# A change to a kernel

A Trainium2 kernel in Tile. Each change is traced through the code before it is run; then its result is given, and at the end why.

## The inputs

From the reference program:

~~~python
D_MODEL = 1024
BATCH = 1
SEQ = 256
DEPTH = 2
DEC_BATCH = 8
DEC_SEQ = 1
PAST_LEN = 1024
PAGE_SIZE = 128
HEAD_DIM = 64
ATT_WIDTH = D_MODEL // 2
N_HEADS = ATT_WIDTH // HEAD_DIM
N_KV = 2
HG = N_HEADS // N_KV
CMP_BLOCK = 32
CMP_STRIDE = 16
CMP_HID = 128
SLC_BLOCK = 64
N_SEL = 16
WINDOW = 512
Q_BLOCK = 128
FORCE_BONUS = 1e6
SSM_INNER = D_MODEL - ATT_WIDTH
SSM_HEAD_DIM = 64
SSM_HEADS = SSM_INNER // SSM_HEAD_DIM
SSM_GROUPS = 2
D_STATE = 64
SSM_CONV = 4
SSM_CHUNK = 128
CONV_DIM = SSM_INNER + 2 * SSM_GROUPS * D_STATE
D_FF = 2816
FFN_CONV = 3
IN_DIM = ATT_WIDTH + 6 * N_KV * HEAD_DIM + 3 * N_HEADS + SSM_INNER + CONV_DIM + SSM_HEADS
EPS = 1e-6
NEG = -1e30
BIG_POS = 2 ** 30
SCALE = HEAD_DIM ** -0.5
kernel_name = 'nsa_mamba2_hymba_convffn_decode_step'
_first_inputs = setup_inputs
_narrow_inputs = setup_inputs
~~~

The reference program's inputs, by name, type and shape:

~~~text
x_prompt: float32 [1, 256, 1024]
x_sample: float32 [8, 1, 1024]
cache_cmp_k: float32 [2, 80, 128, 2, 64]
cache_cmp_v: float32 [2, 80, 128, 2, 64]
cache_slc_k: float32 [2, 80, 128, 2, 64]
cache_slc_v: float32 [2, 80, 128, 2, 64]
state_win_k: float32 [2, 8, 512, 2, 64]
state_win_v: float32 [2, 8, 512, 2, 64]
state_ssm: float32 [2, 8, 8, 64, 64]
state_ssm_conv: float32 [2, 8, 3, 768]
state_ffn_conv: float32 [2, 8, 2, 2816]
page_table: int32 [8, 8]
c_prompt: float32 [1, 1024]
c_sample: float32 [8, 1024]
ada_w: float32 [2, 1024, 6144]
ada_b: float32 [2, 6144]
norm1_g: float32 [2, 1024]
norm2_g: float32 [2, 1024]
w_in: float32 [2, 1024, 2592]
cmpk_w1: float32 [2, 32, 64, 128]
cmpk_b1: float32 [2, 128]
cmpk_w2: float32 [2, 128, 64]
cmpv_w1: float32 [2, 32, 64, 128]
cmpv_b1: float32 [2, 128]
cmpv_w2: float32 [2, 128, 64]
ssm_conv_w: float32 [2, 4, 768]
ssm_conv_b: float32 [2, 768]
dt_bias: float32 [2, 8]
a_log: float32 [2, 8]
d_skip: float32 [2, 8]
ssm_norm_g: float32 [2, 512]
w_out: float32 [2, 1024, 1024]
ffn_w_up: float32 [2, 1024, 5632]
ffn_conv_w: float32 [2, 3, 2816]
ffn_conv_b: float32 [2, 2816]
ffn_w_down: float32 [2, 2816, 1024]
final_g: float32 [1024]
~~~

## The kernel

This version passes the check below. Parts that the changes do not touch are left out, as marked.

~~~python
from contextlib import ExitStack
import numpy as np
import concourse.bass as bass
import concourse.tile as tile
from concourse import mybir
from concourse._compat import with_exitstack
F32 = mybir.dt.float32
F32R = mybir.dt.float32r
I32 = mybir.dt.int32
AF = mybir.ActivationFunctionType
OP = mybir.AluOpType
AX = mybir.AxisListType
ET = mybir.EngineType
NL = 2
D = 1024
TP = 256
NS = 8
T = TP + NS
KC = 8
NFF = 22
PAST = 1024
NPG = 8
NPOOL = 80
NCMP = 63
EPS = 1e-6
TINY = 1.1754943508222875e-38
GELU_C = 0.7978845608028654
CONST_W = {}
from itertools import chain
ADA_BUFS = {"cmp": 3, "att": 2, "ffn": 4}
def _const_array():
    parts = []
    def add(name, a):
        a = np.asarray(a, np.float32)
        b = np.zeros((128, a.shape[1]), np.float32)
        b[:a.shape[0]] = a
        CONST_W[name] = (sum(x.shape[1] for x in parts), b.shape[1])
        parts.append(b)
    i = np.arange(128)
    slopes = 2.0 ** -(np.arange(8) + 1.0)
    r = i
    c4, rr = r // 32, r % 32
    live = rr < 16
    sp, h = rr // 8, rr % 8
    g = h // 4
    smp = 2 * c4 + sp
    slope = np.where(live, slopes[h], 0.0)
    add("ident", np.eye(128))
# ... lines 49 to 52 left out
    same = (smp[:, None] == smp[None, :]) & (g[:, None] == g[None, :]) & live[:, None] & live[None, :]
    add("two", np.eye(2).reshape(1, 4).repeat(128, 0))
    add("same", same)
    q, k = i[:, None], i[None, :]
# ... lines 57 to 76 left out
    add("gmask", gm)
    add("rmask", np.stack([live & (sp == s) for s in range(2)], 1))
    sel = np.zeros((8, 128))
    sel[smp[live], i[live]] = 1.0
# ... lines 81 to 83 left out
    add("sum4", np.tile(np.eye(32), (4, 1)))
    add("iota", np.broadcast_to(np.arange(16.0), (128, 16)))
    return np.concatenate(parts, 1)
CONSTS = _const_array()
@with_exitstack
def decode_step(ctx, tc, I, O):
    nc = tc.nc
    pinned = set()
    class Pinned:
        def __init__(self, name, engine):
            self.name, self.engine = name, engine
        def __getattr__(self, op):
            f = getattr(self.engine, op)
            def emit(*a, **k):
                ins = f(*a, **k)
                if self.name in pinned:
                    tc.keep_in_program_order(ins)
                return ins
            return emit
    V, S, G, PE = [Pinned(*z) for z in (("DVE", nc.vector), ("ACT", nc.scalar), ("POOL", nc.gpsimd), ("PE", nc.tensor))]
    P = ctx.enter_context(tc.tile_pool(name="sb", bufs=1))
    PS = ctx.enter_context(tc.tile_pool(name="ps", bufs=1, space=bass.MemoryType.PSUM))
    uid = [0]
    pools = [P]
    pools_names = ["sb"]
    def begin(name):
        c = tc.tile_pool(name=name, bufs=1, reuse_waits="tile")
        pools.append(c.__enter__())
        pools_names.append(name)
        return c
    def end(c):
        pools.pop()
        pools_names.pop()
        c.__exit__(None, None, None)
    def sb(shape, tag, bufs=1, dt=F32, pool=None):
        uid[0] += 1
        return (pool or P).tile([128] + list(shape), dt, tag=tag, bufs=bufs, name=f"{tag}_{uid[0]}")
    def ps(tag, bufs):
        uid[0] += 1
        return PS.tile([128, 512], F32, tag=tag, bufs=bufs, name=f"ps{tag}_{uid[0]}")
    def at():
        return ps("at", BANKS[0])
    def mm():
        return ps("mm", BANKS[1])
    def sx():
        return ps("at", BANKS[0])
    def fl():
        return ps("fl", 1)
    def s1(n=288):
        return sb([n], "s1", 6)
    def ph(shape, tag, bufs=1, dt=F32):
        return sb(shape, tag, bufs, dt, pools[-1])
    def small(shape, bufs=1, tag=None):
        return sb(shape, tag, bufs, F32, pools[-1])
    load = Pinned("SP", nc.sync).dma_start
    store = nc.gpsimd.dma_start
    cst = sb([CONSTS.shape[1]], "cst")
    K = {n: cst[:, o:o + w] for n, (o, w) in CONST_W.items()}
    ident, ones = K["ident"], K["one"].to_broadcast([128, 128])
    pt = P.tile([1, NS * NPG], I32, name="pt", tag="pt")
    load(pt, I["pt"])
    cT = s1()[:, :256].rearrange("p (a b) -> p a b", a=KC)
    load(cT, I["cT"])
    x = sb([KC, T], "x")
    th = s1()[:, :256].rearrange("p (a b) -> p a b", a=KC)
# ... lines 149 to 154 left out
    def split(src, hi, lo):
        S.activation(hi, src, AF.Copy)
        V.tensor_tensor(lo, src, hi.bitcast(F32), op=OP.subtract)
    def wsplit(src):
        hi = sb([KC, 128], "whi", WB[0], F32R)
        lo = sb([KC, 128], "wlo", WB[1], F32R)
        split(src, hi, lo)
        return hi, lo
    def gemm8(out, w, a, a0=0, first=True, last=True, n=KC):
        whi, wlo = w
        ahi, alo = a
        for k in range(n):
            PE.matmul(out, whi[:, k, :], ahi[:, a0 + k, :], start=first and k == 0, stop=False)
            PE.matmul(out, whi[:, k, :], alo[:, a0 + k, :], start=False, stop=False)
            PE.matmul(out, wlo[:, k, :], ahi[:, a0 + k, :], start=False, stop=last and k == n - 1)
    def together(calls):
        for n, (out, w, a, start, stop) in enumerate(calls):
            if n == 0:
                PE.matmul(out, w, a, start=start, stop=stop)
                continue
            with tc.high_priority():
                tc.keep_in_program_order(PE.matmul(out, w, a, start=start, stop=stop))
    def rsqrt(m, y, t, ti):
        V.tensor_scalar(ti.bitcast(I32), m.bitcast(I32), 1, None, op0=OP.logical_shift_right)
        V.tensor_scalar(y.bitcast(I32), ti.bitcast(I32), -1.0, float(0x5F3759DF), op0=OP.mult, op1=OP.add)
        for _ in range(3):
            V.tensor_tensor(t, y, y, op=OP.mult)
            V.scalar_tensor_tensor(t, t, -0.5, m, op0=OP.mult, op1=OP.mult)
            V.scalar_tensor_tensor(y, t, 1.5, y, op0=OP.add, op1=OP.mult)
    rows = sb([384], "row")
    G.memset(rows, 1.0)
    def inv_roots(acc, n, scale):
# ... lines 187 to 194 left out
        for i in range(n):
            o = mm()[:, :T]
            for c in range(3):
                w = min(128, T - 128 * c)
                PE.matmul(o[:, 128 * c:128 * c + w], y[:w, n * c + i:n * c + i + 1].to_broadcast([w, 128]), ident[:w, :w],
                          start=True, stop=True)
            out.append(o)
        return out
    SUMS = []
    def square(k):
        sq = s1()[:, :T]
        S.activation(sq, x[:, k, :], AF.Square)
        if k == 0:
            SUMS.append(rows[:, :T])
            G.tensor_copy(SUMS[-1], sq)
        elif k < KC - 1:
            G.tensor_tensor(SUMS[-1], SUMS[-1], sq, op=OP.add)
        else:
            acc = at()[:1, :T]
            PE.matmul(acc, K["one"], SUMS[-1], start=True, stop=False)
            PE.matmul(acc, K["one"], sq, start=False, stop=True)
            SUMS[-1] = acc
    def norm(a, sh, hi, lo):
        rs, = inv_roots(SUMS[-1], 1, 1.0 / D)
        ts = sb([KC, NS], "ts", 1)
        V.tensor_tensor(ts, x[:, :, TP:], a[:, :, 1:9], op=OP.mult)
        V.tensor_tensor(ts, ts, rs[:, TP:].unsqueeze(1).to_broadcast([128, KC, NS]), op=OP.mult)
        V.tensor_tensor(ts, ts, sh[:, :, 1:9], op=OP.add)
        S.activation(hi[:, :, TP:], ts, AF.Copy)
        V.tensor_tensor(lo[:, :, TP:], ts, hi[:, :, TP:].bitcast(F32), op=OP.subtract)
        for k in range(KC):
            t = s1()[:, :TP]
            V.scalar_tensor_tensor(t, x[:, k, :TP], a[:, k, 0:1], rs[:, :TP], op0=OP.mult, op1=OP.mult)
            S.activation(hi[:, k, :TP], t, AF.Identity, bias=sh[:, k, 0:1])
            V.scalar_tensor_tensor(lo[:, k, :TP], t, sh[:, k, 0:1], hi[:, k, :TP].bitcast(F32), op0=OP.add,
                                   op1=OP.subtract)
    def residual(m, out, gate):
        V.scalar_tensor_tensor(x[:, m, :TP], out[:, :TP], gate[:, m, 0:1], x[:, m, :TP], op0=OP.mult, op1=OP.add)
        t = sb([NS], "rt", 2)
        V.tensor_tensor(t, out[:, TP:T], gate[:, m, 1:9], op=OP.mult)
        V.tensor_tensor(x[:, m, TP:], x[:, m, TP:], t, op=OP.add)
    def wtile(src):
        t = sb([KC, 128], "st", WB[2])
        load(t, src)
        return t
    def load_pages(dst, src, s, a0, n, p0=0, pn=NPG):
        _, ids = nc.values_load_multi_w_load_instructions(
            pt[0:1, s * NPG + p0:s * NPG + p0 + pn], engines=[ET.SP], min_val=0, max_val=NPOOL - 1,
            skip_runtime_bounds_check_because="page ids of the pool")
        for i, v in enumerate(ids):
            load(dst[:, i], src[bass.ds(v, 1), :, a0:a0 + n, :].rearrange("o p a f -> (o p) a f"))
    MOD = {}
    def run(gen):
        for _ in gen:
            pass
    def ada(l, js):
        if l not in MOD:
            MOD[l] = sb([48, 9], "mod", 2)
            b = sb([48], "adab", 2)
            load(b, I["adab"][l])
            MOD[l, "b"] = b
        for j in js:
            acc = fl()[:, :256]
            for kk in range(0, KC, 2):
                two = []
                for k in (kk, kk + 1):
                    name = pools_names[-1]
                    t = sb([4, 256], "ada", ADA_BUFS[name[:3]], F32, pools[-2] if name == "attn1" else pools[-1])
                    load(t, I["ada"][l, j, k])
                    two.append((k, t))
                together([(acc[32 * g:32 * g + 32, :], cs[:, k, :], t[:, g, :], k == 1, k == KC - 2)
                          for k, t in reversed(two) for g in range(4)])
                yield
            m = sb([256], "adam", 1)
            S.activation(m, acc, AF.Copy)
            tr = fl()
            for i in range(2):
                PE.transpose(tr[:, i * 128:(i + 1) * 128], m[:, i * 128:(i + 1) * 128], ident)
            V.tensor_tensor(MOD[l][:, 8 * j:8 * j + 8, :].rearrange("p (g i) m -> p g i m", g=4),
                            tr[:, :256].rearrange("p (i g m) -> p g i m", i=2, g=4)[:, :, :, 0:9],
                            MOD[l, "b"][:, 8 * j:8 * j + 8].rearrange("p (g i) -> p g i", g=4)
                            .unsqueeze(3).to_broadcast([128, 4, 2, 9]), op=OP.add)
    def gain(l, j, ng):
        a = sb([KC, 9], "gain", 2)
        V.scalar_tensor_tensor(a, MOD[l][:, 8 * j:8 * j + 8, :], 1.0, ng.unsqueeze(2).to_broadcast([128, KC, 9]),
                               op0=OP.add, op1=OP.mult)
        return a
    PAR = {}
    def params(l):
        w = I["par"].shape[2]
        t = sb([w], "par", 2)
        load(t, I["par"][l])
        o = 0
        p = {}
        for name, shape in PAR_SHAPES:
            n = int(np.prod(shape))
            v = t[:, o:o + n]
            o += n
            p[name] = v if len(shape) == 1 else v.rearrange(
                {2: "p (a b) -> p a b", 3: "p (a b c) -> p a b c"}[len(shape)],
                **dict(zip("ab", shape[:-1])))
        h = sb([6 * 5 + NFF * 4], "halfw", 2)
        V.tensor_scalar(h[:, :30], t[:, PAR_OFF["convw"]:PAR_OFF["convw"] + 30], 0.5, None, op0=OP.mult)
        V.tensor_scalar(h[:, 30:], t[:, PAR_OFF["ffnw"]:PAR_OFF["ffnw"] + NFF * 4], 0.5, None, op0=OP.mult)
        p["convh"] = h[:, :30].rearrange("p (a b) -> p a b", a=6)
        p["ffnh"] = h[:, 30:].rearrange("p (a b) -> p a b", a=NFF)
        w2 = sb([2, 64], "w2h", 2)
        V.tensor_scalar(w2, p["cw2"], 0.5, None, op0=OP.mult)
        p["w2h"] = w2
        PAR[l] = p
    def gelu2(u, n):
        for a in range(0, n, 252):
            b = min(n, a + 252)
            t = s1()[:, :b - a]
            S.activation(t, u[:, a:b], AF.Square)
            V.tensor_scalar(t, t, 0.044715, 1.0, op0=OP.mult, op1=OP.add)
            V.tensor_tensor(t, t, u[:, a:b], op=OP.mult)
            S.activation(t, t, AF.Tanh, scale=GELU_C)
            V.scalar_tensor_tensor(u[:, a:b], t, 1.0, u[:, a:b], op0=OP.add, op1=OP.mult)
    CMP = {}
    def compress(l, both, bufs):
# ... lines 316 to 319 left out
        W = {}
        def weights(kv):
            whi = ph([16, 128], f"cwh{kv * both}", 1, F32R)
            wlo = ph([16, 128], f"cwl{kv * both}", 1, F32R)
            for ab in range(2):
                split(wtile(I["cw1"][l, kv, :, 8 * ab:8 * ab + 8, :]), whi[:, 8 * ab:8 * ab + 8, :],
                      wlo[:, 8 * ab:8 * ab + 8, :])
            W[kv] = (whi, wlo)
        def pages(s, kv, n):
            t = ph([NPG, 2 if both else 1, 128], "cpg", bufs)
            load_pages(t[:, :, :n], I["cmpc"][l], s, kv, n)
            return t
        def unit(kv, sp, raws):
            whi, wlo = W[kv]
            acc = ps("o", 1)
            o = acc[:, :252].rearrange("p (s n) -> p s n", s=2)
            first = True
            for jh in range(2):
                chi = sb([4, 2, 128], "whi", WB[0], F32R)
                clo = sb([4, 2, 128], "wlo", WB[1], F32R)
                for s in range(2):
                    src = raws[s].rearrange("p a (j m) -> p j a m", j=8)[:, jh * 4:jh * 4 + 4]
                    dhi, dlo = [z[:, :, s, :].rearrange("p j (q m) -> p j q m", q=NPG) for z in (chi, clo)]
                    S.activation(dhi, src, AF.Copy)
                    V.tensor_tensor(dlo, src, dhi.bitcast(F32), op=OP.subtract)
                for j in range(4):
                    for ab in range(2):
                        jj = ab * 8 + jh * 4 + j
                        a0 = 2 * ab
                        for w, d in ((whi, chi), (whi, clo), (wlo, chi)):
                            PE.matmul(o, w[:, jj, :], d[:, j, :, a0:a0 + 126], start=first,
                                      stop=(jh == 1 and j == 3 and ab == 1 and w is wlo))
                            first = False
            hid = ph([2, 126], "hid", 2)
            S.activation(hid, o, AF.Identity, bias=p["cb1"][:, kv:kv + 1])
            gelu2(hid.rearrange("p s n -> p (s n)"), 252)
            return kv, sp, hid
        def second(kv, sp, hid):
            hv = hid.rearrange("p s (n g) -> p g s n", g=2)
            o = sx()
            if kv == 0:
                for g in range(2):
                    PE.matmul(o[64 * g:64 * g + 64, :126].rearrange("p (s n) -> p s n", s=2), p["w2h"][:, 0, :],
                              hv[:, g], start=True, stop=True)
                S.activation(kc[:, 2 * sp:2 * sp + 2, :], o[:, :126].rearrange("p (s n) -> p s n", s=2), AF.Copy)
                return
            for s in range(2):
                for g in range(2):
                    PE.matmul(o[:NCMP, s * 128 + g * 64:s * 128 + g * 64 + 64], hv[:, g, s], p["w2h"][:, 1, :],
                              start=True, stop=True)
            S.activation(vc[:NCMP, 2 * sp:2 * sp + 2, :], o[:NCMP, :256].rearrange("p (s n) -> p s n", s=2), AF.Copy)
        late = None
        order = [(kv, sp) for sp in range(4) for kv in range(2)] if both else [(kv, sp) for kv in range(2) for sp in range(4)]
        for kv, sp in order:
            if kv not in W:
                weights(kv)
            if not both:
                raws = [pages(s, kv, 1)[:, :, 0, :] for s in (2 * sp, 2 * sp + 1)]
            elif kv == 0:
                pair = [pages(s, 0, 2 if sp else 1) for s in (2 * sp, 2 * sp + 1)]
            elif sp == 0:
                for s in range(2):
                    load_pages(pair[s][:, :, 1:], I["cmpc"][l], s, 1, 1)
            if both:
                raws = [r[:, :, kv, :] for r in pair]
            new = unit(kv, sp, raws)
            if late:
                second(*late)
            late = new
            yield
        second(*late)
    def mtile(src, h, out=None):
        out = mm() if out is None else out
        gemm8(out[:, :T], wsplit(wtile(src)), h)
        return out
    def layer(l, A, pa, early, done, side, fill):
        p = PAR[l]
        def pha(shape, tag, bufs=1, dt=F32):
            return sb(shape, tag, bufs, dt, A)
        mod = MOD[l]
        hhi = sb([KC, T], "hhi", 1, F32R)
        hlo = sb([KC, T], "hlo", 1, F32R)
        norm(gain(l, 1, p["ng1"]), mod[:, 0:8, :], hhi, hlo)
        h = (hhi, hlo)
        for _ in range(GAP[l]):
            next(side, None)
        pb = begin(f"attn{l}") if early is None else None
        def slot(tag, shape, dt=F32):
            return sb(shape, tag, dict(whi=WB[0], wlo=WB[1], st=WB[2])[tag], dt)
        order = (0, 2, 4, 6, 1, 3, 5, 7)
        ring = []
        def fetch():
            n = len(ring)
            i, s = n // NS, order[n % NS]
            if i > 2:
                return
            t = ph([1024], "page", PAGES)
            if i == 2:
                load(t, I["wst"][l, s])
                v = t.rearrange("p (a c f) -> p a c f", a=2, c=4)
                ring.append((v[:, 0], v[:, 1]))
            else:
                v = t.rearrange("p (c a f) -> p c a f", a=2, c=4)
                load_pages(v, I["slcc"][l], s, 0, 2, 4 * i, 4)
                ring.append((v[:, :, 0, :], v[:, :, 1, :]))
        first = iter(()) if early is None else early()
        w = sb([KC, 32], "st", WB[2])
        load(w, I["wgd"][l])
        o = mm()
        for k4 in range(0, KC, 4):
            for n in range(2):
                for c in range(4):
                    PE.matmul(o[32 * c:32 * c + 32, :T], w[:, k4 + c, :], h[n][:, k4 + c, :].bitcast(F32),
                              start=k4 == 0 and n == 0, stop=k4 > 0 and n == 1)
        S.activation(rows[:, :T], o[:, :T], AF.Copy)
        gdp = at()
        gdv = gdp[:, :96].rearrange("p (t c) -> p t c", t=3)
        for t in range(3):
            PE.matmul(gdv[:, t, :], rows[:, t * 128:(t + 1) * 128], K["sum4"], start=True, stop=True)
        gates = pha([3, 24], "gates", 1)
        S.activation(gates, gdv[:, :, :24], AF.Exp, scale=-1.0)
        V.tensor_scalar(gates, gates, 1.0, None, op0=OP.add)
        V.reciprocal(gates, gates)
        dt = pha([3, 8], "dt", 1)
        V.tensor_tensor(dt, gdv[:, :, 24:32], p["dtb"].unsqueeze(1).to_broadcast([128, 3, 8]), op=OP.add)
        mx, sz, sy, sa = [pha([3, 8], f"sp{i}") for i in range(4)]
        V.tensor_scalar(mx, dt, 0.0, None, op0=OP.max)
        V.scalar_tensor_tensor(sz, mx, -2.0, dt, op0=OP.mult, op1=OP.add)
        S.activation(sz, sz, AF.Exp)
        V.tensor_scalar(sy, sz, 2.0, None, op0=OP.add)
        V.reciprocal(sy, sy)
        V.tensor_tensor(sz, sz, sy, op=OP.mult)
        V.tensor_tensor(sy, sz, sz, op=OP.mult)
        V.tensor_scalar(sa, sy, 1.0 / 15.0, None, op0=OP.mult)
        for d in (13.0, 11.0, 9.0, 7.0, 5.0, 3.0):
            V.scalar_tensor_tensor(sa, sa, 1.0 / d, sy, op0=OP.add, op1=OP.mult)
# ... lines 456 to 461 left out
        cst_in = pha([6, 32], "cstin", 1)
        load(cst_in, I["convst"][l])
        cout = pha([6, 35], "cout", 1)
        xc = pha([6, 288], "xc", 1)
        for m in range(6):
            if m % SX == 0:
                next(side, None)
            for _ in range(EARLY):
                next(first, None)
            o = mtile(I["win"][l, 10 + m], h)
            r = sb([291], "xr", 2)
# ... lines 473 to 483 left out
            V.scalar_tensor_tensor(xc[:, m, :], t, 1.0, a, op0=OP.add, op1=OP.mult)
        store(O["conv"][l], cout)
        zz = pha([4, T], "zz", 1)
        def gating():
            for m in range(4):
# ... lines 489 to 496 left out
                yield
            outs.append(sb([KC, T], "hhi", 1, F32R))
            outs.append(sb([KC, T], "hlo", 1, F32R))
        q = pha([4, T], "q", 1)
        kv = pha([6, T], "kv", 1)
        for m in list(range(4, 10)) + list(range(4)):
            if m % SQ == 0:
                next(side, None)
            for _ in range(EARLY):
                next(first, None)
            if pb is not None and len(ring) < PAGES:
                fetch()
            o = mtile(I["win"][l, m], h)
            if m < 4:
                S.activation(q[:, m, :], o[:, :T], AF.Copy, scale=0.125)
            else:
                S.activation(kv[:, m - 4, :], o[:, :T], AF.Copy)
        store(O["kv"][l], kv)
        vt = pha([2, 2, 128], "vt", 1)
        vn = pha([2, 128], "vn", 1)
        for b, m in ((0, 3), (1, 5)):
# ... lines 518 to 522 left out
            S.activation(vn[:8, b], o[:8, 256:384], AF.Copy)
        run(first)
        run(side)
        if pb is None:
            done()
            pb = begin(f"attn{l}")
        def samples():
            for sp in range(2):
                for g in range(2):
                    V.tensor_copy(qz[64 * g:64 * g + 64, sp::2, 8 * sp + 4 * g:8 * sp + 4 * g + 4],
                                  q[64 * g:64 * g + 64, :, TP + sp::2].rearrange("p j c -> p c j"))
            kc, vc = CMP[l]
            rgp = sx()
# ... lines 536 to 551 left out
            V.tensor_copy(slf, selfp[:, :2])
            while len(ring) < PAGES:
                fetch()
            pc = small([NCMP], 1, "pc")
# ... lines 556 to 587 left out
            def base(i, sc):
                G.iota(sc, pattern=[[1, 512]], base=(-1024, -512, -512)[i], channel_multiplier=0,
                       allow_small_or_imprecise_dtypes=True)
                if i == 2:
                    V.tensor_scalar(sc, sc, K["slope"], None, op0=OP.mult)
                    return
                v = sc.rearrange("p (b k) -> p b k", k=64)
                V.scalar_tensor_tensor(v, v, K["slope"], pen[:, 8 * i:8 * i + 8].unsqueeze(2).to_broadcast([128, 8, 64]),
                                       op0=OP.mult, op1=OP.add)
            def scores(i, sc):
                o = sx()
                for n, s in enumerate(order):
                    c = s // 2
                    PE.matmul(o[32 * c:32 * c + 32, :], qz[:, s, :], ring[NS * i + n][0], start=s % 2 == 0, stop=s % 2 == 1)
                V.tensor_tensor(sc, sc, o, op=OP.add)
            def transposed(sc, pT):
                o = mm()
                for j in range(4):
                    PE.transpose(o[:, j * 128:(j + 1) * 128], sc[:, j * 128:(j + 1) * 128], ident)
                S.activation(pT, o.rearrange("p (a b) -> p a b", a=4), AF.Copy)
            def values(i, pT, out, cmp=False):
                Ov = mm()[:, :256].rearrange("p (s f) -> p s f", s=2)
                for sp in range(2):
                    if cmp:
                        for c in range(4):
                            rows = slice(32 * c, 32 * c + 32)
                            PE.matmul(Ov[rows, sp, :], pcT[:NCMP, rows], vc[:NCMP, 2 * c + sp, :], start=sp == 0, stop=False,
                                      skip_group_check=True)
                    for ch in range(4):
                        for c in range(4):
                            rows = slice(32 * c, 32 * c + 32)
                            PE.matmul(Ov[rows, sp, :], pT[:, ch, rows], ring[NS * i + 4 * sp + c][1][:, ch, :],
                                      start=sp == 0 and ch == 0 and not cmp, stop=sp == 1 and ch == 3, skip_group_check=True)
                    for c in range(4):
                        fetch()
                if out is None:
                    out = small([128], 1, "ov" + "s-w"[i])
                    V.tensor_scalar(out, Ov[:, 0, :], K["rmask"][:, 0:1], None, op0=OP.mult)
                else:
                    V.scalar_tensor_tensor(out, Ov[:, 0, :], K["rmask"][:, 0:1], out, op0=OP.mult, op1=OP.add)
                V.scalar_tensor_tensor(out, Ov[:, 1, :], K["rmask"][:, 1:2], out, op0=OP.mult, op1=OP.add)
# ... lines 629 to 633 left out
            for i in range(2):
# ... lines 635 to 641 left out
                if i == 0:
# ... lines 643 to 645 left out
                    V.tensor_tensor(sm[:, 4:5], sm[:, 2:3], sm[:, 3:4], op=OP.add)
                else:
                    V.tensor_scalar(sm[:, 5:6], sm[:, 0:1], -1.0, sm[:, 1:2], op0=OP.mult, op1=OP.min)
                    V.tensor_tensor(sm[:, 6:7], sm[:, 5:6], sm[:, 1:2], op=OP.subtract)
# ... lines 650 to 769 left out
        def prompt():
# ... lines 771 to 798 left out
            def transposed(sc):
                out = []
                for g in range(2):
                    o = mm()
                    for a in range(3):
                        PE.transpose(o[:, a * 128:(a + 1) * 128], sc[:, g, a, :], ident)
                    out.append(ph([3, 128], "pT2", 2))
                    S.activation(out[g], o[:, :384].rearrange("p (a b) -> p a b", a=3), AF.Copy)
                return out
            def values(pT, acc, b):
                for a in range(2):
                    for g in range(2):
                        gs = slice(64 * g, 64 * g + 64)
                        PE.matmul(acc[gs, 128 * a:256], vt[:, b, a, gs], pT[g][:, 2 * a:2 + a, :], start=b == 0 and a == 0,
                                  stop=False)
            waiting, pT3 = [], None
            for i in range(8 + LAG):
                if pT3 is not None:
                    for g in range(2):
                        gs = slice(64 * g, 64 * g + 64)
# ... lines 819 to 821 left out
                if i < 8:
                    waiting.append(scores(i // 2, i % 2, (2, 4)[i % 2]))
                yield
                if i < LAG:
# ... lines 826 to 829 left out
                j, b = divmod(i - LAG, 2)
                pT = transposed(waiting.pop(0))
                yield
                if b == 0:
# ... lines 834 to 836 left out
                if b == 1:
                    run(blk)
                    run(gates_z)
                    o = at()
                    for z in range(4):
                        PE.transpose(o[:15, z * 128:(z + 1) * 128], branch["p"][:, 4 * (z // 2) + j, z % 2, :], ident)
                    pT3 = ph([2, 256], "pT3", 1)
                    S.activation(pT3[:15], o[:15].rearrange("p (g t) -> p g t", g=2), AF.Copy)
                yield
# ... lines 846 to 848 left out
            split(acc, outs[0][:, j, :TP], outs[1][:, j, :TP])
        y = ph([4, T], "y", 1)
        spare = [slot(n, [KC, 128], F32R) for n in ("whi", "wlo")]
        outs = []
        def mb():
            return ps("at", BANKS[0])
        def space_prompt():
# ... lines 856 to 858 left out
            V.tensor_copy(cum, csp[:, :16].rearrange("p (t h) -> p t h", t=2))
            cbee = ph([1024], "mam", 2).rearrange("p (a b c) -> p a b c", a=2, b=4)
            cb = cbee[:, 0].rearrange("p (g c) l -> p g c l", g=2)
            for g in range(2):
# ... lines 863 to 868 left out
                S.activation(cb[:, g], o[:, :256].rearrange("p (c l) -> p c l", c=2), AF.Copy)
            xdt = ph([1024], "mam", 2).rearrange("p (a b c) -> p a b c", a=2, b=8)
            xw = slot("st", [2, 8, 64])
            bt = ph([2, 128], "bt", 1)
            for c in range(2):
                o = mb()
# ... lines 875 to 886 left out
            LM = []
            for c in range(2):
                lm = slot(("whi", "wlo")[c], [8, 128])
                LM.append(lm)
                for hh in range(2):
                    o = mb()
# ... lines 893 to 913 left out
            for c in range(2):
                for g in range(2):
                    PE.matmul(stp[64 * g:64 * g + 64, c * 256:(c + 1) * 256], bt[:, c, 64 * g:64 * g + 64],
                              xw[:, c, 4 * g:4 * g + 4, :], start=True, stop=True)
            hs = ph([4, 64], "hs", 1)
            S.activation(hs, stp[:, 0:256].rearrange("p (h e) -> p h e", h=4), AF.Copy)
            hf = ph([4, 64], "hf", 1)
            V.tensor_tensor(hf, hs, dec.unsqueeze(2).to_broadcast([128, 4, 64]), op=OP.mult)
            V.tensor_tensor(hf, hf, stp[:, 256:512].rearrange("p (h e) -> p h e", h=4), op=OP.add)
            store(O["ssmp"][l], hf.rearrange("p h e -> p (h e)"))
            yield
            for g in range(2):
# ... lines 926 to 942 left out
        def space_samples():
# ... lines 944 to 968 left out
            ys = small([4, NS], 1, "ys")
            bds = [ph([1024], "mam", 2) for _ in range(2)]
            for g in range(2):
                V.tensor_tensor(bds[g][:8].rearrange("p (b s n) -> p b s n", b=2, s=NS),
                                bc[:8, :, 64 * g:64 * g + 64].unsqueeze(2).to_broadcast([8, 2, NS, 64]),
                                ident[:8, :8].unsqueeze(1).unsqueeze(3).to_broadcast([8, 2, NS, 64]), op=OP.mult)
            for g in range(2):
                yield
                h0 = slot("st", [2, NS, 64])
                load(h0, I["ssm"][l, :, 2 * g:2 * g + 2])
                G.tensor_tensor(h0, h0, dec_s[:, 2 * g:2 * g + 2, :].unsqueeze(3).to_broadcast([128, 2, NS, 64]), op=OP.mult)
                u = slot("st", [2, NS, 64])
                for b in range(2):
# ... lines 982 to 985 left out
                    for i in range(2):
                        if b == 0:
                            V.tensor_tensor(u[:, i], dtx[:, 2 * g + i, :].unsqueeze(2).to_broadcast([128, NS, 64]), ov_,
                                            op=OP.mult)
                        else:
                            V.tensor_tensor(u[:, i], h0[:, i], ov_, op=OP.mult)
                    if b == 0:
                        G.tensor_tensor(h0, h0, u, op=OP.add)
                        store(O["ssms"][l, :, 2 * g:2 * g + 2], h0)
                V.tensor_reduce(ys[:, 2 * g:2 * g + 2, :], u, axis=AX.X, op=OP.add)
            V.tensor_copy(y[:, :, TP:], ys)
        def gate():
            run(gates_z)
            acc = at()[:2, :T]
            for g in range(2):
                for i in range(2):
# ... lines 1002 to 1007 left out
                    S.activation(sq, y[:, m, :], AF.Square)
                    PE.matmul(acc, K["two"][:, 2 * g:2 * g + 2], sq, start=m == 0, stop=m == 3)
            yield
            roots = inv_roots(acc, 2, 1.0 / 256)
# ... lines 1012 to 1018 left out
            for m in range(KC):
                yield
                w = slot("st", [4, 128])
                load(w, I["wout"][l, m, :, 4:])
                i = 4 * (m % 2)
                hi, lo = [z[:, i:i + 4] for z in spare]
# ... lines 1025 to 1027 left out
                residual(m, o, mod[:, 16:24, :])
        blk = blocks()
        gates_z = gating()
        bg = dict(S=samples(), P=prompt(), M=chain(space_prompt(), space_samples(), gate()), B=blk, Z=gates_z, A=chain(*fill))
        pinned.update(PINS)
        for c in SEQ[l]:
            next(bg[c], None)
        while bg:
            for c in CYCLE:
                if c in bg and next(bg[c], bg) is bg:
                    del bg[c]
        pinned.clear()
        end(pb)
        end(pa)
        for m in range(KC):
            w = slot("st", [4, 128])
            load(w, I["wout"][l, m, :, :4])
            hi, lo = [slot(n, [4, 128], F32R) for n in ("whi", "wlo")]
            split(w, hi, lo)
            o = mm()
            gemm8(o[:, :T], (hi, lo), outs, 0, n=4)
            if m:
                square(m - 1)
            residual(m, o, mod[:, 16:24, :])
        square(KC - 1)
        hhi = sb([KC, T], "hhi", 1, F32R)
        hlo = sb([KC, T], "hlo", 1, F32R)
        norm(gain(l, 4, p["ng2"]), mod[:, 24:32, :], hhi, hlo)
        h = (hhi, hlo)
        pf = begin(f"ffn{l}")
        fst = ph([NFF, 24], "fst", 1)
        load(fst, I["ffnst"][l])
        fout = ph([NFF, 26], "fout", 1)
        AH = [ph([KC, T], "act", 6, F32R) for _ in range(3)]
        AL = [ph([KC, T], "act", 6, F32R) for _ in range(3)]
        bg = [compress(l + 1, 0, 4), chain(ada(l, (5,)), ada(l + 1, (0, 1)))] if l + 1 < NL else [iter(()), ada(l, (5,))]
        old = [(a, s) for a in range(NL) for s in range(NS)] if l + 1 == NL else []
        for f in range(NFF):
            if f % 2 == 0:
                next(bg[0], None)
            if f % 2 == 0 or f < 4:
                next(bg[1], None)
            o = mtile(I["wup"][l, 2 * f], h)
            r = sb([282], "xr", 2)
            G.memset(r[:, 0:2], 0.0)
            G.tensor_copy(r[:, 258:282], fst[:, f, :])
            S.activation(r[:, 2:258], o[:, :TP], AF.Copy)
            S.activation(r[:, 260:282:3], o[:, TP:T], AF.Copy)
            G.tensor_copy(fout[:, f, :], r[:, 256:282])
            if old and f >= 2:
                a, i = old.pop()
                tc.keep_in_program_order(store(O["wst"][a, i], I["wst"][a, i]))
            a = sb([280], "xa", 2)
            S.activation(a, r[:, 0:280], AF.Identity, scale=p["ffnh"][:, f, 0:1], bias=p["ffnh"][:, f, 3:4])
            for k in range(1, 3):
                V.scalar_tensor_tensor(a, r[:, k:k + 280], p["ffnh"][:, f, k:k + 1], a, op0=OP.mult, op1=OP.add)
            t = s1()[:, :280]
            S.activation(t, a, AF.Tanh)
            V.scalar_tensor_tensor(a, t, 1.0, a, op0=OP.add, op1=OP.mult)
            o = mtile(I["wup"][l, 2 * f + 1], h, at())
            u = s1()[:, :T]
            V.tensor_tensor(u[:, :TP], a[:, :TP], o[:, :TP], op=OP.mult)
            V.tensor_tensor(u[:, TP:], a[:, 258:280:3], o[:, TP:T], op=OP.mult)
            split(u, AH[f // 8][:, f % 8, :], AL[f // 8][:, f % 8, :])
        store(O["ffn"][l], fout)
        for b in bg:
            run(b)
        rest = ada(l + 1, (2, 3)) if l + 1 < NL else iter(())
        steps = DOWN
        o = None
        for b in range(NFF):
                if b % 2 == 0 and steps:
                    steps -= 1
                    next(rest, None)
                whi, wlo = wsplit(wtile(I["wdn"][l, b]))
                for i in range(8):
                    m, k = divmod(b * 8 + i, NFF)
                    if k == 0:
                        o = mm()
                    ah, al = AH[k // 8][:, k % 8, :], AL[k // 8][:, k % 8, :]
                    PE.matmul(o[:, :T], whi[:, i, :], ah, start=k == 0, stop=False)
                    PE.matmul(o[:, :T], whi[:, i, :], al, start=False, stop=False)
                    PE.matmul(o[:, :T], wlo[:, i, :], ah, start=False, stop=k == NFF - 1)
                    if k == NFF - 1:
                        residual(m, o, mod[:, 40:48, :])
                    if k == NFF // 2 and m:
                        square(m - 1)
        square(KC - 1)
        end(pf)
        return rest
    params(0)
    pa = begin("att0")
    A = pools[-1]
    p0 = begin("cmp0")
    units, third = compress(0, 1, 4), ada(0, (0, 1))
    for i in range(len(START)):
        next(units)
        if i == 0:
            load(cst, I["consts"])
            load(x, I["xT"])
        for _ in range(START[i]):
            next(third, None)
        if i == 1:
            for k in range(KC):
                square(k)
    run(third)
    params(1)
    rest = layer(0, A, pa, lambda: units, lambda: end(p0), ada(0, (2, 3)), [ada(0, (4,))])
    pa = begin("att1")
    layer(1, pools[-1], pa, None, lambda: None, chain(rest, ada(1, (4,))), [])
    rs, = inv_roots(SUMS[-1], 1, 1.0 / D)
    fg = sb([KC], "fg", 1)
    load(fg, I["fg"])
    for k in range(KC):
        t = s1()[:, :T]
        V.scalar_tensor_tensor(t, x[:, k, :], fg[:, k:k + 1], rs, op0=OP.mult, op1=OP.mult)
        (nc.sync, nc.scalar)[k % 2].dma_start(O["y"][:, k, :], t)
PAR_SHAPES = [("ng1", (8,)), ("ng2", (8,)), ("convw", (6, 5)), ("ffnw", (NFF, 4)), ("dtb", (8,)), ("alog", (8,)),
              ("dsk", (4,)), ("sng", (4,)), ("cb1", (2,)), ("cw2", (2, 64))]
PAR_OFF = {}
_o = 0
for _n, _s in PAR_SHAPES:
    PAR_OFF[_n] = _o
    _o += int(np.prod(_s))
WB = (3, 3, 4)
PAGES, PSC = 8, 3
BANKS = (4, 2)
LAG = 2
WAITS = (0, 0, 0, 1, 1)
SEQ = ("ZBPPMASZPZMBMZZASPSZPPPPSPZAMMMBPSPPZMMAPMMBPPMMSAPBMSPMSASPMBZSMPSPMMSPSPMMPSPPPPPMPPPMPPPMSSSPMAMPAPPMMAPPMMSMP",) * 2
CYCLE = "PMZSPAMPSMPBMZ"
GAP = (0, 0)
DOWN = 4
PINS = ()
START, EARLY = (3, 3, 2, 0), 1
SX, SZ, SQ = 1, 1, 1
RATE = (1, 1, 2, 1)
OUTS = {"y": (128, KC, T), "kv": (NL, 128, 6, T), "wst": (NL, NS, 128, 1024),
        "ssmp": (NL, 128, 256), "ssms": (NL, 128, 4, NS, 64), "conv": (NL, 128, 6, 35), "ffn": (NL, 128, NFF, 26)}
def _layout(inp):
    f = {k: np.asarray(v) for k, v in inp.items()}
    A = {}
    ca = np.ascontiguousarray
    A["consts"] = CONSTS
    A["pt"] = f["page_table"].reshape(1, -1).astype(np.int32)
    tok = np.concatenate([f["x_prompt"][0], f["x_sample"][:, 0]], 0)
    A["xT"] = ca(tok.reshape(T, KC, 128).transpose(2, 1, 0))
    c = np.concatenate([f["c_prompt"], f["c_sample"], np.zeros((23, D), np.float32)], 0)
    A["cT"] = ca(c.reshape(32, KC, 128).transpose(2, 1, 0))
    A["ada"] = ca(f["ada_w"].reshape(NL, KC, 128, 6, 4, 256).transpose(0, 3, 1, 2, 4, 5))
    A["adab"] = ca(f["ada_b"].reshape(NL, 48, 128).transpose(0, 2, 1))
    def vec(a, n):
        return a.reshape(NL, n, 128).transpose(0, 2, 1)
    dsk = np.repeat(f["d_skip"], 64, axis=1)
    rep = lambda a: np.broadcast_to(a[:, None, :], (NL, 128, a.shape[1]))
    parts = {
        "ng1": vec(f["norm1_g"], 8), "ng2": vec(f["norm2_g"], 8),
        "convw": np.concatenate([f["ssm_conv_w"], f["ssm_conv_b"][:, None]], 1).reshape(NL, 5, 6, 128).transpose(0, 3, 2, 1),
        "ffnw": np.concatenate([f["ffn_conv_w"], f["ffn_conv_b"][:, None]], 1).reshape(NL, 4, NFF, 128).transpose(0, 3, 2, 1),
        "dtb": rep(f["dt_bias"]), "alog": rep(f["a_log"]),
        "dsk": vec(dsk, 4), "sng": vec(f["ssm_norm_g"], 4),
        "cb1": np.stack([f["cmpk_b1"], f["cmpv_b1"]], 2),
        "cw2": np.stack([f["cmpk_w2"], f["cmpv_w2"]], 2),
    }
    A["par"] = ca(np.concatenate([parts[n].reshape(NL, 128, -1) for n, _ in PAR_SHAPES], 2))
    w = f["w_in"]
    qcols = w[:, :, :512].reshape(NL, D, 2, 4, 64).transpose(0, 1, 3, 2, 4).reshape(NL, D, 512)
    kvcols = w[:, :, 512:1280]
    gt = w[:, :, 1280:1304]
    z = w[:, :, 1304:1816]
    xbc = w[:, :, 1816:2584]
    dtr = w[:, :, 2584:2592]
    allc = np.concatenate([qcols, kvcols, xbc, z], 2)
    def tiles(a):
        n, kk, m = a.shape
        return ca(a.reshape(n, kk // 128, 128, m // 128, 128).transpose(0, 3, 2, 1, 4))
    A["win"] = tiles(allc)
    gd = np.concatenate([gt, dtr], 2)
# ... lines 1206 to 1213 left out
    def w1(a):
        return a.reshape(NL, 16, 2, 64, 128).transpose(0, 2, 3, 1, 4).reshape(NL, 128, 16, 128)
    A["cw1"] = ca(np.stack([w1(f["cmpk_w1"]), w1(f["cmpv_w1"])], 1))
    def cmp(a):
        b = a.reshape(NL, NPOOL, 8, 8, 2, 2, 64)
        return b.transpose(0, 1, 4, 6, 3, 2, 5).reshape(NL, NPOOL, 128, 128)
    A["cmpc"] = ca(np.stack([cmp(f["cache_cmp_k"]), cmp(f["cache_cmp_v"])], 3))
    sk = f["cache_slc_k"].reshape(NL, NPOOL, 128, 128).transpose(0, 1, 3, 2)
    sv = f["cache_slc_v"].reshape(NL, NPOOL, 128, 128)
    A["slcc"] = ca(np.stack([sk, sv], 3))
    wk = f["state_win_k"].reshape(NL, NS, 512, 128).transpose(0, 1, 3, 2)
    wv = f["state_win_v"].reshape(NL, NS, 4, 128, 128).transpose(0, 1, 3, 2, 4).reshape(NL, NS, 128, 512)
    A["wst"] = ca(np.concatenate([wk, wv], 3))
    A["ssm"] = ca(f["state_ssm"].reshape(NL, NS, 4, 128, 64).transpose(0, 3, 2, 1, 4))
    zero = np.zeros((NL, NS, 1, 768), np.float32)
# ... lines 1229 to 1235 left out
def _outputs(r):
# ... lines 1237 to 1240 left out
    for i in range(4):
        out.append(ca(kv[:, i, :TP]).reshape(NL, 1, TP, 2, 64))
        out.append(ca(kv[:, i, TP:]).reshape(NL, NS, 1, 2, 64))
    w = r["wst"].reshape(NL, NS, 128, 2, 4, 128)
    wk = w[:, :, :, 0].transpose(0, 1, 3, 4, 2).reshape(NL, NS, 512, 128)
    wv = w[:, :, :, 1].transpose(0, 1, 3, 2, 4).reshape(NL, NS, 512, 128)
    for old, i in ((wk, 4), (wv, 5)):
        out.append(ca(kv[:, i, :TP]).reshape(NL, 1, TP, 2, 64))
        out.append(np.concatenate([old[:, :, 1:], kv[:, i, TP:][:, :, None]], 2).reshape(NL, NS, 512, 2, 64))
    hf = r["ssmp"].reshape(NL, 2, 64, 4, 64).transpose(0, 1, 3, 4, 2)
    out.append(ca(hf).reshape(NL, 1, 8, 64, 64))
    out.append(ca(r["ssms"].reshape(NL, 128, 4, NS, 64).transpose(0, 3, 2, 1, 4)).reshape(NL, NS, 8, 64, 64))
    cv = r["conv"].reshape(NL, 128, 6, 35).transpose(0, 3, 2, 1).reshape(NL, 35, 768)
    out.append(ca(cv[:, None, :3]))
    out.append(ca(cv[:, 3:].reshape(NL, NS, 4, 768)[:, :, 1:]))
    fo = r["ffn"].reshape(NL, 128, NFF, 26).transpose(0, 3, 2, 1).reshape(NL, 26, 2816)
    out.append(ca(fo[:, None, :2]))
    out.append(ca(fo[:, 2:].reshape(NL, NS, 3, 2816)[:, :, 1:]))
    return tuple(out)
def kernel(**inputs):
# ... lines 1261 to 1264 left out
    I, O, feed = {}, {}, {}
    for n, a in arrays.items():
        feed[f"in_{n}_dram"] = np.ascontiguousarray(a)
        I[n] = nc.dram_tensor(f"in_{n}_dram", a.shape, mybir.dt.from_np(a.dtype), kind="ExternalInput").ap()
    for n, shape in OUTS.items():
        O[n] = nc.dram_tensor(f"out_{n}_dram", shape, F32, kind="ExternalOutput").ap()
# ... lines 1271 to 1275 left out
~~~

## The check

Each version is built for the chip and then run in the instruction-level simulator with its race detector on. The run must end, and the outputs must be finite and agree with the reference within bounds. A version can fail by a data race, a semaphore race, a deadlock, NaN or inf, wrong values, a read of memory that it has not written, or a refusal by the build. The simulator fills memory that was never written with NaN and refuses most reads of bytes that still belong to an earlier tile. Tile gives a tile its slot at its first write; tiles of one tag take their slots in the order in which the code first writes them, while other ready work may be reordered; a deadlock over slots is found when the kernel is built. The race detector takes semaphore waits and drains, with what follows from them, as order. Queue order serves between TensorE's matmuls and transposes, except in the row-tile case below; on another engine it does not order a compute instruction's write after an earlier compute instruction's read, whatever the distance. It also counts as data races, when nothing orders them, two engines on one PSUM bank and 32-partition quadrant, reads included; two matmuls from different row tiles of one tiling mode into one bank and quadrant; and two Pool instructions in which different Q7 cores both read or both write the same 16 partitions, the cores being counted from each operand's start partition. A wait on an engine's compute instruction covers its earlier compute instructions. Most reads of SBUF or PSUM bytes last written under another tensor's name are refused, padding included.

## Change 1, to the kernel above

~~~diff
--- before.py
+++ after.py
@@ -247,7 +247,7 @@
     def run(gen):
         for _ in gen:
             pass
-    def ada(l, js):
+    def ada(l, js, wide=0):
         if l not in MOD:
             MOD[l] = sb([48, 9], "mod", 2)
             b = sb([48], "adab", 2)
@@ -257,11 +257,15 @@
             acc = fl()[:, :256]
             for kk in range(0, KC, 2):
                 two = []
+                if wide:
+                    t = ph([2, 4, 256], "cpg", wide)
+                    two = [(kk, t[:, 0]), (kk + 1, t[:, 1])]
                 for k in (kk, kk + 1):
                     name = pools_names[-1]
-                    t = sb([4, 256], "ada", ADA_BUFS[name[:3]], F32, pools[-2] if name == "attn1" else pools[-1])
-                    load(t, I["ada"][l, j, k])
-                    two.append((k, t))
+                    if not wide:
+                        t = sb([4, 256], "ada", ADA_BUFS[name[:3]], F32, pools[-2] if name == "attn1" else pools[-1])
+                        two.append((k, t))
+                    load(two[k - kk][1], I["ada"][l, j, k])
                 together([(acc[32 * g:32 * g + 32, :], cs[:, k, :], t[:, g, :], k == 1, k == KC - 2)
                           for k, t in reversed(two) for g in range(4)])
                 yield
@@ -376,10 +380,7 @@
             if not both:
                 raws = [pages(s, kv, 1)[:, :, 0, :] for s in (2 * sp, 2 * sp + 1)]
             elif kv == 0:
-                pair = [pages(s, 0, 2 if sp else 1) for s in (2 * sp, 2 * sp + 1)]
-            elif sp == 0:
-                for s in range(2):
-                    load_pages(pair[s][:, :, 1:], I["cmpc"][l], s, 1, 1)
+                pair = [pages(s, 0, 2) for s in (2 * sp, 2 * sp + 1)]
             if both:
                 raws = [r[:, :, kv, :] for r in pair]
             new = unit(kv, sp, raws)
@@ -416,6 +417,7 @@
             t = ph([1024], "page", PAGES)
             if i == 2:
                 load(t, I["wst"][l, s])
+                store(O["wst"][l, s], t)
                 v = t.rearrange("p (a c f) -> p a c f", a=2, c=4)
                 ring.append((v[:, 0], v[:, 1]))
             else:
@@ -1061,7 +1063,6 @@
         AH = [ph([KC, T], "act", 6, F32R) for _ in range(3)]
         AL = [ph([KC, T], "act", 6, F32R) for _ in range(3)]
         bg = [compress(l + 1, 0, 4), chain(ada(l, (5,)), ada(l + 1, (0, 1)))] if l + 1 < NL else [iter(()), ada(l, (5,))]
-        old = [(a, s) for a in range(NL) for s in range(NS)] if l + 1 == NL else []
         for f in range(NFF):
             if f % 2 == 0:
                 next(bg[0], None)
@@ -1074,9 +1075,6 @@
             S.activation(r[:, 2:258], o[:, :TP], AF.Copy)
             S.activation(r[:, 260:282:3], o[:, TP:T], AF.Copy)
             G.tensor_copy(fout[:, f, :], r[:, 256:282])
-            if old and f >= 2:
-                a, i = old.pop()
-                tc.keep_in_program_order(store(O["wst"][a, i], I["wst"][a, i]))
             a = sb([280], "xa", 2)
             S.activation(a, r[:, 0:280], AF.Identity, scale=p["ffnh"][:, f, 0:1], bias=p["ffnh"][:, f, 3:4])
             for k in range(1, 3):
@@ -1119,18 +1117,18 @@
     pa = begin("att0")
     A = pools[-1]
     p0 = begin("cmp0")
-    units, third = compress(0, 1, 4), ada(0, (0, 1))
-    for i in range(len(START)):
+    units = compress(0, 1, 4)
+    load(x, I["xT"])
+    shift = ada(0, (0, 1), 4)
+    for k in range(KC - 1):
+        square(k)
+    for _ in range(3):
+        next(shift)
+    load(cst, I["consts"])
+    square(KC - 1)
+    run(shift)
+    for _ in range(FIRST):
         next(units)
-        if i == 0:
-            load(cst, I["consts"])
-            load(x, I["xT"])
-        for _ in range(START[i]):
-            next(third, None)
-        if i == 1:
-            for k in range(KC):
-                square(k)
-    run(third)
     params(1)
     rest = layer(0, A, pa, lambda: units, lambda: end(p0), ada(0, (2, 3)), [ada(0, (4,))])
     pa = begin("att1")
@@ -1159,7 +1157,7 @@
 GAP = (0, 0)
 DOWN = 4
 PINS = ()
-START, EARLY = (3, 3, 2, 0), 1
+FIRST, EARLY = 1, 1
 SX, SZ, SQ = 1, 1, 1
 RATE = (1, 1, 2, 1)
 OUTS = {"y": (128, KC, T), "kv": (NL, 128, 6, T), "wst": (NL, NS, 128, 1024),
~~~

### Trace

1. The hunks, in order.
 - `ada` gains `wide=0`. With it set, each pair of chunks lives in one tile `ph([2, 4, 256], "cpg", wide)`; otherwise tag "ada" as before. The load target becomes `two[k - kk][1]`.
 - `compress`: for `both`, `pages(s, 0, 2)` for every `sp`; the later second-half load for `sp == 0` is gone.
 - `fetch`: for `i == 2`, `store(O["wst"][l, s], t)` on the Pool queue, from a "page" tile.
 - FFN: the list `old` and its DRAM-to-DRAM copies are removed.
 - Prologue: `x` loads first, squares 0 to 6 run, three `next(shift)`, then `cst`, square 7, the rest of `shift`, then `FIRST` units.
 - Constants: `START` becomes `FIRST = 1`; `EARLY` stays 1.
 Partly left out: `_const_array`, `_layout`, `_outputs`, `blocks`, `compress`, `gate`, `gating`, `inv_roots`, `kernel`, `prompt`, `scores`, `space_prompt`, `space_samples`.

2. `ada` indexing. Wide, kk=0: `two = [(0, t[:, 0]), (1, t[:, 1])]`; k=0 loads `two[0][1]`, k=1 loads `two[1][1]`. At kk=6 the indices `k - kk` are again 0 and 1. Each destination is [128, 4, 256], the shape of `I["ada"][l, j, k]`. Not wide: the append comes before the load, so at k=kk the list has one entry and index 0 exists; at k=kk+1 index 1 exists. Inside the comprehension, `t` is the entry of `reversed(two)`, not the wide tile. `start` is `k == 1`, first of the reversed first pair; `stop` is `k == 6`, last of the reversed last pair. The accumulation is unchanged.

3. Which pool does `ph` use? `pools[-1]` at the time of the call. `shift` starts at `next(shift)` after `p0 = begin("cmp0")` and is exhausted by `run(shift)` before `layer` begins, so all eight wide tiles are in cmp0. Their size is 2·4·256·4 = 8192 bytes; a page tile is 8·2·128·4 = 8192 bytes, both with `bufs` 4. The slot size and count do not grow.

4. Can "cpg" slots lock up? First writes in code order: j=0 tiles at kk 0, 2, 4, 6 take slots 0 to 3; the j=1 tile at kk=0 takes slot 0 after the first pair's eight matmuls. Those matmuls need `cs`, the loaded tile and the one "fl" bank. The bank goes acc(j=0), tr(j=0), acc(j=1), tr(j=1): `S.activation(m, acc, AF.Copy)` is written before `tr` is first written, and the `V.tensor_tensor` into `MOD` reads `tr` before the next acc. As an "fl" holder `tr` waits for no later "cpg" tile: it needs only `m`, `ident` and the bank. Then pages follow: sp=0 takes two slots, sp=1 the other two, sp=2 reuses sp=0's after units (0,0) and (1,0) have read them. At most two pairs are live in four slots, so this closes.

5. Constants before their load? Squares 0 to 6 use `AF.Square` on `x`, `G.tensor_copy` into `rows` and `G.tensor_tensor` adds; none touches `K`. The three nexts cover kk = 0, 2, 4 of j=0, which use `cs` and weights only. The first use of `ident` by `ada` is `PE.transpose(tr[...], m[...], ident)` after the kk=6 yield, resumed in `run(shift)`, behind `load(cst, I["consts"])`. `square(KC - 1)` uses `K["one"]` and also stands after that load. `cs` comes from left-out lines ahead of both prologues, untouched by the move. The read order against `cst` holds.

6. `rows` and SUMS. `G.memset(rows, 1.0)` precedes; `square(0)` appends `rows[:, :T]` and copies, 1 to 6 add in place, 7 matmuls SUMS and the last `sq` into `at()[:1, :T]`. Its reader is `inv_roots(SUMS[-1], 1, 1.0 / D)` in `norm`. "at" has 4 banks. With `FIRST = 1`, one unit runs before `layer`, and `late` is None there, so `second` and its `sx()` are not called. No extra "at" allocation lies between, and `norm` is the first thing in `layer`. No slot pressure there.

7. MOD. `norm` reads `mod[:, 0:8]` and `gain(l, 1, ...)` reads columns 8 to 15; these are j = 0 and 1, both finished by `run(shift)`. `ada(0, (2, 3))` as `side` finds `l in MOD` and uses narrow tiles: name "cmp0" gives `ADA_BUFS["cmp"]`, 3 bufs of 4096 bytes, the same "ada" tag in cmp0 that `third` used. The total of cmp0 is unchanged.

8. Seven units now run inside `layer`. They need seven nexts plus one for the final `second`; the two loops offer 6 + 10 = 16, and `run(first)` follows anyway, before `done()` ends cmp0. Do the shared tags "whi", "wlo", "st" hold across a `next`? `wtile` results in `weights(kv)` are split at once; `chi`, `clo` are consumed by matmuls inside `unit`; `mtile` consumes its own pair. `w` for `wgd` is read before the first `next(first)`. `gdp` is read by `gates` and `dt` in lines printed before the loop. `hid` has 2 bufs: `late` and `new`. "o" is read by the `hid` activation within the same unit. Each tile's readers are in code before the slot's next writer.

9. Page data. `load_pages(t[:, :, :2], ..., kv=0, n=2)` writes `dst[:, i]` as [128, 2, 128] for i = 0..7, the whole tile. Unit (0,0) reads index 0, (1,0) index 1 through `raws = [r[:, :, kv, :] for r in pair]`. For kv=1, `pair` keeps the value set by kv=0 of the same `sp`, since the order is sp outer. Nothing is read unwritten, including under the wide tile's old name, because all 8192 bytes are rewritten.

10. Are all sixteen `wst` blocks stored? `ring` fills to `PAGES` = 8 (i=0, s over `order`). Each `values` call fetches 2·4 = 8 entries, so the calls for i=0 and i=1 bring n = 8..23, and n ≥ 24 returns at `if i > 2`. n = 16..23 gives i=2, s = 0,2,4,6,1,3,5,7: all eight, in each layer. The calls themselves are partly unprinted, but attention over i=2 reads `ring[16..23]`, which must exist. `O["wst"][l, s]` is (128, 1024), `t` is [128, 1024] F32: a plain SBUF-to-DRAM copy, legal from Pool. Values equal the old DRAM copy of `I["wst"]`.

11. Order around that store. It reads `t` after its load, and shares it only with matmul reads; nothing rewrites `t`. Its slot release includes the DMA as a reader, so a later owner, or the ffn pool after `end(pb)`, waits. The Trainium skill says a DMA has landed only at its full semaphore count; Tile emits that wait for the load before the store. Could the store block a Pool op its load depends on? The load waits for `values` matmuls of an earlier page, whose scores use `G.iota` from `base`, but that iota is a dependency ancestor of the store, hence ahead of it on Pool. No cycle.

12. The removed FFN copies: their `keep_in_program_order` tied only that store's position; no other printed line reads `O["wst"]` or `old`. Each DRAM block now has one writer. `START` has no remaining printed use; `FIRST` is defined at module level before the kernel is called.

13. Weighing. No fault was followed to a failure. The riskiest new access is the wide modulation tile sharing "cpg" with page tiles; `run(shift)` before `next(units)`, with equal 8192-byte full writes, closes it. Second is the Pool store of a ring page, closed by single-owner reads and a tracked release. The remaining risk is in scheduling around unprinted lines. The forecast is a pass.

Verdict before the run: it passes the check (chance of passing: 87 in 100).

### Result

The version passed the check. It also gave the right result on a Trainium2 chip.

## Why change 1 passed

A near version read memory that it had not written, or went out of bounds:

~~~text
RuntimeError: Attempt to read data for sbuf tensor cst_1_61 (id: 6) accessed memory that's uninitialized
~~~

From that version to this one:

~~~diff
--- before.py
+++ after.py
@@ -1120,8 +1120,12 @@
     units = compress(0, 1, 4)
     load(x, I["xT"])
-    for k in range(KC):
+    shift = ada(0, (0, 1), 4)
+    for k in range(KC - 1):
         square(k)
-    run(ada(0, (0, 1), 4))
+    for _ in range(3):
+        next(shift)
     load(cst, I["consts"])
+    square(KC - 1)
+    run(shift)
     for _ in range(FIRST):
         next(units)
~~~

The easiest place to break was the new prologue, which uses work that needs no constants to cover the late `load(cst, I["consts"])`. `K` is only a set of views of `cst`. In program order a reader traced before that load has no write to depend on.

Two readers matter. `square(KC - 1)` takes the last branch, with `PE.matmul(acc, K["one"], SUMS[-1], ...)` and a second matmul on `K["one"]`. `ada` resumes after its fourth yield into `PE.transpose(..., ident)`. Squares 0 to 6 read only `x`, their own `s1` squares and `rows`, and three `next(shift)` reach only kk = 0, 2 and 4, which use `cs` and weights. Both readers are therefore written after the load.

The near version ran `for k in range(KC)` and the whole of `ada(0, (0, 1), 4)` ahead of the load, so both read `cst` before its write in code. Its message names `cst_1_61` as uninitialized. It does not name the instruction; the matmuls on `K["one"]` or the transposes with `ident` are the likely readers. The deciding rule, that most reads of never-written memory fail, comes from the check and the message.

The `wst` stores hold too: `fetch` at `i == 2` covers all eight samples per layer, each tile stored after its load.

The trace in hindsight. Step 5 decided it: it separates squares 0 to 6 and the pairs kk = 0, 2, 4 from the readers of `K["one"]` and `ident`, exactly the split the near version lacks. The recounts hold: 8192 bytes for both "cpg" tiles, eight wide tiles, seven units left for 16 nexts, and fetches n = 16 to 23 for `wst`. Step 10 leaned on left-out calls of `values`, and step 11 on unprinted uses of the ring; the correct outputs and the clean race check settle those for this version. Steps 4 and 8 argued slot order, and the successful build settles that no slot cycle exists.

To carry over. When a load of constants is moved later to hide it behind other work, list each reader traced before it, including last-iteration branches and the code after a generator's yield. Check that none takes a view of the tile being loaded.
